# Band attention regrouped from single heads to head pairs: schedule, PSUM use order, score buffers, value products and their evacuation

A Trainium2 kernel in raw Bass, reviewed for correctness before it was run.

## The reference

~~~python
import jax, jax.numpy as jnp
from jax import lax
import numpy as np
D_MODEL = 1024
BATCH = 1
SEQ = 512
DEPTH = 2
DEC_BATCH = 1
DEC_SEQ = 32
PAST_LEN = 256
CHUNK = 64
D_MIX = D_MODEL
A_HEADS = 4
A_DV = (D_MIX // 2) // A_HEADS
A_DK = A_DV // 2
A_RANK = 16
A_TAU = 16.0
A_QK = A_HEADS * A_DK
A_VW = A_HEADS * A_DV
B_HEADS = 8
B_HD = (D_MIX // 2) // B_HEADS
B_W = B_HEADS * B_HD
B_LEFT_CHUNKS = 8
B_LEFT = B_LEFT_CHUNKS * CHUNK
REL_CLIP = 128
SPLITS = (A_QK, A_QK, A_VW, A_RANK, A_VW, B_W, B_W, B_W)
N_IN = A_QK + A_QK + A_VW + A_RANK + A_VW + B_W + B_W + B_W
D_FF = 2816
EPS = 1e-6
kernel_name = "hybrid_gla_chunkband_streaming_step"
def rmsnorm(x, g):
    x32 = x.astype(jnp.float32)
    y = x32 * lax.rsqrt(jnp.mean(x32 * x32, axis=-1, keepdims=True) + EPS)
    return (y * g.astype(jnp.float32)).astype(x.dtype)
def swiglu(h, wg, wu, wd):
    return (jax.nn.silu(h @ wg) * (h @ wu)) @ wd
def project(h, w_in, w_alpha, b_alpha):
    B, T, _ = h.shape
    z = h @ w_in
    offs = []
    acc = 0
    for s in SPLITS[:-1]:
        acc += s
        offs.append(acc)
    aq, ak, av, ag, ar, bq, bk, bv = jnp.split(z, offs, axis=-1)
    log_a = jax.nn.log_sigmoid((ag @ w_alpha + b_alpha).astype(jnp.float32)) / A_TAU
    hd = lambda t, n: t.reshape(B, T, n, -1)
    return (hd(aq, A_HEADS), hd(ak, A_HEADS), hd(av, A_HEADS), hd(log_a, A_HEADS), ar,
            hd(bq, B_HEADS), hd(bk, B_HEADS), hd(bv, B_HEADS))
def gla_chunked(q, k, v, log_a, s0):
    B, T, H, DK = q.shape
    DV = v.shape[-1]
    c = min(CHUNK, T)
    n = T // c
    f32 = jnp.float32
    q = q.astype(f32).reshape(B, n, c, H, DK) * (DK ** -0.5)
    k = k.astype(f32).reshape(B, n, c, H, DK)
    vv = v.astype(f32).reshape(B, n, c, H, DV)
    b = jnp.cumsum(log_a.astype(f32).reshape(B, n, c, H, DK), axis=2)
    b_last = b[:, :, -1:]
    q_dec = q * jnp.exp(b)
    scores = jnp.einsum('bnihd,bnjhd->bnhij', q_dec, k * jnp.exp(-b))
    causal = jnp.tril(jnp.ones((c, c), dtype=bool))
    scores = jnp.where(causal, scores, 0.0)
    o_intra = jnp.einsum('bnhij,bnjhv->bnihv', scores, vv)
    u = jnp.einsum('bnjhd,bnjhv->bnhdv', k * jnp.exp(b_last - b), vv)
    decay = jnp.exp(b_last[:, :, 0])
    def step(s, inp):
        d, du = inp
        return d[..., None] * s + du, s
    s_final, s_prev = lax.scan(step, s0.astype(f32),
                               (jnp.moveaxis(decay, 1, 0), jnp.moveaxis(u, 1, 0)))
    s_prev = jnp.moveaxis(s_prev, 0, 1)
    o_inter = jnp.einsum('bnihd,bnhdv->bnihv', q_dec, s_prev)
    o = (o_intra + o_inter).reshape(B, T, H, DV).astype(v.dtype)
    return o, s_final
def rel_bias(table, rel):
    return table[:, jnp.clip(rel, -REL_CLIP, REL_CLIP) + REL_CLIP]
def attend(q, k, v, bias, valid):
    s = jnp.einsum('bihd,bjhd->bhij', q, k).astype(jnp.float32) * (q.shape[-1] ** -0.5)
    s = s + bias[None].astype(jnp.float32)
    if valid is not None:
        s = jnp.where(valid, s, -1e30)
    p = jax.nn.softmax(s, axis=-1).astype(v.dtype)
    return jnp.einsum('bhij,bjhd->bihd', p, v)
def band_attn_prompt(q, k, v, bias_table):
    B, T, H, D = q.shape
    n = T // CHUNK
    KB = B_LEFT + CHUNK
    pad = ((0, 0), (B_LEFT, 0), (0, 0), (0, 0))
    kp = jnp.pad(k, pad)
    vp = jnp.pad(v, pad)
    rel = jnp.arange(CHUNK)[:, None] - jnp.arange(KB)[None, :] + B_LEFT
    bias = rel_bias(bias_table, rel)
    def one_chunk(ci):
        start = ci * CHUNK
        qc = lax.dynamic_slice_in_dim(q, start, CHUNK, axis=1)
        kc = lax.dynamic_slice_in_dim(kp, start, KB, axis=1)
        vc = lax.dynamic_slice_in_dim(vp, start, KB, axis=1)
        valid = (start - B_LEFT + jnp.arange(KB)) >= 0
        return attend(qc, kc, vc, bias, valid[None, :])
    out = lax.map(one_chunk, jnp.arange(n))
    return jnp.moveaxis(out, 0, 1).reshape(B, T, H, D)
def band_attn_sample(q, k, v, ck, cv, bias_table):
    T = q.shape[1]
    W = ck.shape[1]
    kk = jnp.concatenate([ck.astype(k.dtype), k], axis=1)
    vv = jnp.concatenate([cv.astype(v.dtype), v], axis=1)
    rel = jnp.arange(T)[:, None] - jnp.arange(W + T)[None, :] + W
    return attend(q, kk, vv, rel_bias(bias_table, rel), None)
def merge(o_gla, r, gla_norm, o_att, attn_norm, w_out):
    B, T = o_gla.shape[:2]
    g = rmsnorm(o_gla, gla_norm).reshape(B, T, A_VW) * jax.nn.silu(r)
    a = rmsnorm(o_att, attn_norm).reshape(B, T, B_W)
    return jnp.concatenate([g, a], axis=-1) @ w_out
def setup_inputs(seed: int = 0) -> dict:
    key = jax.random.key(seed)
    ks = jax.random.split(key, 24)
    nrm = lambda k, shape, scale: jax.random.normal(k, shape, jnp.float32) * scale
    W = min(B_LEFT, PAST_LEN)
    return {
        "x_prompt": nrm(ks[0], (BATCH, SEQ, D_MODEL), 1.0),
        "x_sample": nrm(ks[1], (DEC_BATCH, DEC_SEQ, D_MODEL), 1.0),
        "state_gla": nrm(ks[2], (DEPTH, DEC_BATCH, A_HEADS, A_DK, A_DV), 1.0),
        "cache_k": nrm(ks[3], (DEPTH, DEC_BATCH, W, B_HEADS, B_HD), 1.0),
        "cache_v": nrm(ks[4], (DEPTH, DEC_BATCH, W, B_HEADS, B_HD), 1.0),
        "norm_ffn1": 1.0 + nrm(ks[5], (DEPTH, D_MODEL), 0.02),
        "w_ffn1_gate": nrm(ks[6], (DEPTH, D_MODEL, D_FF), D_MODEL ** -0.5),
        "w_ffn1_up": nrm(ks[7], (DEPTH, D_MODEL, D_FF), D_MODEL ** -0.5),
        "w_ffn1_down": nrm(ks[8], (DEPTH, D_FF, D_MODEL), D_FF ** -0.5),
        "norm_mix": 1.0 + nrm(ks[9], (DEPTH, D_MODEL), 0.02),
        "w_in": nrm(ks[10], (DEPTH, D_MODEL, N_IN), D_MODEL ** -0.5),
        "w_alpha": nrm(ks[11], (DEPTH, A_RANK, A_QK), A_RANK ** -0.5),
        "b_alpha": nrm(ks[12], (DEPTH, A_QK), 0.1),
        "gla_norm": 1.0 + nrm(ks[13], (DEPTH, A_DV), 0.02),
        "attn_bias": nrm(ks[14], (DEPTH, B_HEADS, 2 * REL_CLIP + 1), 0.5),
        "attn_norm": 1.0 + nrm(ks[15], (DEPTH, B_HD), 0.02),
        "w_out": nrm(ks[16], (DEPTH, D_MIX, D_MODEL), D_MIX ** -0.5),
        "norm_ffn2": 1.0 + nrm(ks[17], (DEPTH, D_MODEL), 0.02),
        "w_ffn2_gate": nrm(ks[18], (DEPTH, D_MODEL, D_FF), D_MODEL ** -0.5),
        "w_ffn2_up": nrm(ks[19], (DEPTH, D_MODEL, D_FF), D_MODEL ** -0.5),
        "w_ffn2_down": nrm(ks[20], (DEPTH, D_FF, D_MODEL), D_FF ** -0.5),
        "final_norm": 1.0 + nrm(ks[21], (D_MODEL,), 0.02),
    }
def reference(x_prompt, x_sample, state_gla, cache_k, cache_v,
              norm_ffn1, w_ffn1_gate, w_ffn1_up, w_ffn1_down,
              norm_mix, w_in, w_alpha, b_alpha, gla_norm, attn_bias, attn_norm, w_out,
              norm_ffn2, w_ffn2_gate, w_ffn2_up, w_ffn2_down, final_norm):
    hp, hs = x_prompt, x_sample
    Bp = hp.shape[0]
    Wp = min(B_LEFT, hp.shape[1])
    gla_p, k_p, v_p, gla_s, k_s, v_s = [], [], [], [], [], []
    for l in range(DEPTH):
        hp = hp + 0.5 * swiglu(rmsnorm(hp, norm_ffn1[l]), w_ffn1_gate[l], w_ffn1_up[l], w_ffn1_down[l])
        hs = hs + 0.5 * swiglu(rmsnorm(hs, norm_ffn1[l]), w_ffn1_gate[l], w_ffn1_up[l], w_ffn1_down[l])
        aq, ak, av, la, ar, bq, bk, bv = project(rmsnorm(hp, norm_mix[l]), w_in[l], w_alpha[l], b_alpha[l])
        s0 = jnp.zeros((Bp, A_HEADS, A_DK, A_DV), jnp.float32)
        og, sp = gla_chunked(aq, ak, av, la, s0)
        oa = band_attn_prompt(bq, bk, bv, attn_bias[l])
        hp = hp + merge(og, ar, gla_norm[l], oa, attn_norm[l], w_out[l])
        gla_p.append(sp)
        k_p.append(bk[:, -Wp:])
        v_p.append(bv[:, -Wp:])
        aq, ak, av, la, ar, bq, bk, bv = project(rmsnorm(hs, norm_mix[l]), w_in[l], w_alpha[l], b_alpha[l])
        og, ss = gla_chunked(aq, ak, av, la, state_gla[l])
        oa = band_attn_sample(bq, bk, bv, cache_k[l], cache_v[l], attn_bias[l])
        hs = hs + merge(og, ar, gla_norm[l], oa, attn_norm[l], w_out[l])
        gla_s.append(ss)
        k_s.append(bk)
        v_s.append(bv)
        hp = hp + 0.5 * swiglu(rmsnorm(hp, norm_ffn2[l]), w_ffn2_gate[l], w_ffn2_up[l], w_ffn2_down[l])
        hs = hs + 0.5 * swiglu(rmsnorm(hs, norm_ffn2[l]), w_ffn2_gate[l], w_ffn2_up[l], w_ffn2_down[l])
    y_prompt = rmsnorm(hp, final_norm)
    y_sample = rmsnorm(hs, final_norm)
    return (y_prompt, y_sample,
            jnp.stack(gla_p), jnp.stack(k_p), jnp.stack(v_p),
            jnp.stack(gla_s), jnp.stack(k_s), jnp.stack(v_s))
_drawn_inputs = setup_inputs
def setup_inputs(seed=0):
    import zlib
    import numpy as np
    out = dict(_drawn_inputs(seed))
    spreads = {}
    factors = {'norm_ffn1': 3.46,
     'gla_norm': 18.368,
     'attn_norm': 11.804,
     'norm_ffn2': 6.444,
     'final_norm': 7.512}
    for name, (base, spread) in spreads.items():
        noise = np.random.default_rng([zlib.crc32(name.encode()), seed]).standard_normal(out[name].shape)
        drawn = base * np.exp(spread * noise) if base else spread * noise
        out[name] = __import__('jax').numpy.asarray(drawn.astype(out[name].dtype))
    for name, factor in factors.items():
        out[name] = (out[name] * factor).astype(out[name].dtype)
    return out
~~~

## The kernel before

This version passed the check below.

Parts that the change does not touch are left out, as marked.

~~~python
from contextlib import ExitStack
import concourse.bass as bass
from concourse import mybir
from concourse.alu_op_type import AluOpType as ALU
f32 = mybir.dt.float32
f32r = mybir.dt.float32r
i32 = mybir.dt.int32
ACT = mybir.ActivationFunctionType
AX = mybir.AxisListType
P = 128
DEPTH = 2
D_MODEL = 1024
D_FF = 2816
SEQ, DEC = 512, 32
T = SEQ + DEC
HALF = T // 2
KT = D_MODEL // P
FT = D_FF // P
FINAL_DVE = KT - 2
GROUPS = [(0, 3), (3, 7), (7, 11)]
BLOCKS = FT
SUB = 4 * P
CH = 64
A_HEADS, A_DK, A_DV, RANK = 4, 64, 128, 16
B_HEADS, HD = 8, 64
CACHE = 256
NKEY = CACHE + T
REL = 128
BAND = 512
EXT = BAND + P
TAU = 16.0
EPS = 1e-6
NEG = -1e30
TT = [(tt * P, P) for tt in range(SEQ // P)] + [(SEQ, DEC)]
NTT = len(TT)
DOWN_UNITS = len(GROUPS) * KT
IN_UNITS = 1 + 8 + 1 + 4 + 12
MIX = DOWN_UNITS
ALPHA = MIX + 9
SIDE = ALPHA + 1
SIDE_UNITS = [("v", j) for j in range(4)] + [(c, j) for j in range(4) for c in "qk"] + [("r", j) for j in range(4)]
OUT = MIX + IN_UNITS
FFN2 = OUT + KT
UNITS = FFN2 + DOWN_UNITS
assert UNITS % 2 == 0
ITEMS = [(qt, 2 * j + par) for j in range(B_HEADS // 2) for qt in range(NTT) for par in range(2)]
PAIR_ITEMS = 2 * NTT
def schedule():
    at = {}
    def spread(steps, first, end):
        for n, step in enumerate(steps):
            slot = first + n * (end - first) // len(steps)
            at.setdefault((slot // KT, slot % KT), []).append(step)
    for tt in range(NTT):
        at[(0, 2 + tt)] = [("AVT", tt)]
        at[(7, 1 + tt)] = [("V", tt), ("A_SUMS", tt)]
    gla = []
    for t in range(NTT + 1):
        gla += [("KT", t), ("AT", t)] * (t < NTT) + [("O", t - 1)] * (t >= 1) + [("U", t)] * (t < NTT)
    spread(gla, 3 * KT + 3, 7 * KT)
    spread([("ITEM", n) for n in range(len(ITEMS) + 2)], 8 * KT + 2, 16 * KT - 6)
    at[(15, 4)] = [("MERGE", 0)]
    at[(15, 5)] = [("MERGE", 1)]
    return at
SCHEDULE = schedule()
ORDER = [step for slot in sorted(SCHEDULE) for step in SCHEDULE[slot]]
SQ_STEPS = 2 * KT - 3
MERGE = [4, 5, 6, 0, 1, 2, 3, 7]
PAIRED = [0, 4, 1, 5, 2, 6, 3, 7]
STRAIGHT = list(range(KT))
EVENS_FIRST = [0, 2, 4, 6, 1, 3, 5, 7]
X_SUMS = DOWN_UNITS + KT + DOWN_UNITS
PRODUCTS = ["a11", "a12", "s1", "s2", "s4", "s3", "a22"]
BANK = {"a11": "A", "a12": "B", "s1": "C", "s2": "A", "s4": "C", "s3": "A", "a22": "D"}
TAKEN = ["a11", "s1", "s2", "a22"]
IN_ORDER = [(p, kk) for p in PRODUCTS for kk in range(4)]
FIRST_ORDER = ([(p, kk) for p in ("a11", "a12", "s1") for kk in range(3)] + [(p, 3) for p in ("a11", "a12", "s1")] + [("s2", kk) for kk in range(3)] + [("a22", kk) for kk in range(3)]
# ... lines 78 to 97 left out
RAW_ORDER = raw_order()
RAW_POS = {what: n for n, what in enumerate(RAW_ORDER)}
def steps_of(unit, k=None):
    return [s for kk in (range(KT) if k is None else [k]) for s in SCHEDULE.get((unit, kk), [])]
VECTORS = {"g1": (DEPTH + 1) * KT, "gm": DEPTH * KT, "g2": DEPTH * KT, "ggla": DEPTH, "gatt": DEPTH, "balpha": 2 * DEPTH}
# ... lines 103 to 114 left out
def encoder_step(nc, xT, bias_rev, vectors,
# ... lines 116 to 118 left out
    with ctx:
        def sb(name, shape, dt=f32, scope=ctx):
            return scope.enter_context(nc.sbuf_tensor(name, shape, dt))
        def sem(name):
            return ctx.enter_context(nc.semaphore(name))
# ... lines 124 to 129 left out
        S = sb("S", [P, T])
# ... lines 131 to 174 left out
            eb = sb("eb", [P, 2, T], f32, gla_scope)
            av = sb("av", [P, NTT, 512], f32, gla_scope)
            kend = sb("kend", [P, NTT, 256], f32, gla_scope)
            st = sb("st", [P, 2, SEQ // CH + 1, A_DV], f32, gla_scope)
            st_s = sb("st_s", [P, 2, 2, A_DV], f32, gla_scope)
            atm = sb("atm", [P, 2, 2, 2, P], f32, gla_scope)
        bv = sb("bv", [P, NTT, 512])
        cv = sb("cv", [P, CACHE // P, 512])
        bt = sb("bt", [P, B_HEADS, BAND])
        sc = sb("sc", [P, 2, BAND])
        pt = sb("pt", [P, 2, BAND])
        oB = sb("oB", [P, NTT, 512])
        nmax = sb("nmax", [P, NTT, B_HEADS])
        rsum = sb("rsum", [P, NTT, B_HEADS])
        rinv = sb("rinv", [P, NTT, B_HEADS])
        first_squares = [ev[:, 1, n, :] for n in range(2)] + [tk[:, 1, n, :, :].rearrange("p a b -> p (a b)") for n in range(2)]
        first_squares += [tmp[:, 0, :], tmp[:, 1, :], sil[:, :], sq_tmp[:, :]]
        unit_hi, unit_lo = wh + [yh], wl + [yl]
        squares_out = tmp[:, :, :].rearrange("p a t -> p (a t)")
        pu = [ctx.enter_context(nc.psum_tensor(f"pu{s}", [P, 2, 512], f32)) for s in range(2)]
        px = [ctx.enter_context(nc.psum_tensor(f"px{s}", [P, 2, 512], f32)) for s in range(2)]
        skew = nc.dram_tensor("skew", [DEPTH, B_HEADS, P, BAND], f32, kind="Internal").ap()
        ext_dram = nc.dram_tensor("ext_dram", [DEPTH * B_HEADS, EXT], f32, kind="Internal").ap()
        def bank(n):
            return px[(n % 4) // 2][:, n % 2, :]
        def pair(s, side=None):
# ... lines 201 to 266 left out
        OUTS = 4 * 16
        uses = []
        for kind, n in ORDER:
            if kind == "AT" or kind == "O":
                uses += [(kind, n, 0), (kind, n, 1)]
            elif kind == "U":
                uses += [("U", n, c) for c in range(2 if n < NTT - 1 else 1)]
            elif kind in ("MERGE", "A_SUMS"):
                pass
            elif kind == "ITEM":
                uses += [("SC", n)] * (n < len(ITEMS)) + [("PV", n - 2)] * (n >= 2) + [("PT", n - 1)] * (1 <= n <= len(ITEMS))
            else:
                uses.append((kind, n))
        use_no = {u: n for n, u in enumerate(uses)}
        pe_out = Signal(sem("pe_out"), uses)
        act_free = Signal(sem("act_free"), [u for u in uses if u[0] in ("AVT", "O", "V", "PT", "PV")])
        dve_free = Signal(sem("dve_free"), [u for u in uses if u[0] in ("KT", "AT", "SC")])
        state_made = Signal(sem("state_made"), [(tt, c, t) for tt in range(NTT)
                                                for c in range(2 if tt < NTT - 1 else 1) for t in range(2)])
        z_free = Signal(sem("z_free"), [("side", k) for k in MERGE[:-1]] + [("out", k) for k in EVENS_FIRST[:-1]])
# ... lines 287 to 321 left out
        def wait_left(engine, layer, u):
# ... lines 323 to 325 left out
            elif u in act_free.at:
                wait_for(engine, act_free, layer, u)
            else:
                wait_for(engine, dve_free, layer, u)
# ... lines 330 to 410 left out
        def _(pool):
# ... lines 412 to 457 left out
            for layer in range(0, DEPTH):
                U = layer * UNITS
# ... lines 460 to 520 left out
        def _(pe):
# ... lines 522 to 602 left out
            def down(f, g):
                i0, i1 = GROUPS[g]
                tiles = 2 * (i1 - i0)
                U = down_unit(f, g, 0)
                side = sides(f, g)[0]
                pe.wait_ge(quad_made, 2 * (first_block(f, g) + tiles - 2) + 2)
                for lo, hi in ((0, tiles - 2), (tiles - 2, tiles)):
                    for s in range(2):
# ... lines 611 to 616 left out
                        if hi == tiles:
                            mm.then_inc(unit_done, 1)
                for n in range(2, KT):
                    products(U + n, n % 3, tiles, hh, hl, out=side[n % 2])
            def ffn(f):
                for g, (i0, i1) in enumerate(GROUPS):
# ... lines 623 to 625 left out
                    down(f, g)
            def use(layer, u):
                n = use_no[u]
                if n >= 4:
                    wait_left(pe, layer, uses[n - 4])
                return bank(n)
            def transposes(layer, u, blocks, rows_in, rows_out):
                out = use(layer, u)
                for n, b in enumerate(blocks):
                    mm = pe.transpose(out[0:rows_out, n * rows_in:(n + 1) * rows_in], b, ident[0:rows_in, 0:rows_in])
                mm.then_inc(*pe_out.of(u))
            pe.wait_ge(const_made, 11)
            for layer in range(0, DEPTH):
# ... lines 639 to 647 left out
                for t, dst in ((0, pu[1]), (1, px[0])):
                    for a in range(2):
                        for n, (w, z) in enumerate(((wh, agh), (wh, agl), (wl, agh))):
                            mm = pe.matmul(dst[:, a, 0:HALF], w[1][0:RANK, t * P:(t + 1) * P],
                                           z[:, a * HALF:(a + 1) * HALF], start=(n == 0), stop=(n == 2))
                mm.then_inc(unit_done, 1)
                def forget_gate_left():
                    pe.wait_ge(evacuated, layer * UNITS + (ALPHA + 3))
                def gla_added(tt):
                    wait_for(pe, act_free, layer, ("AVT", tt))
                    wait_for(pe, dve_free, layer, ("KT", tt))
                    for c in range(2 if tt < NTT - 1 else 1):
                        j = slice(c * CH, c * CH + (CH if tt < NTT - 1 else DEC))
                        out = use(layer, ("U", tt, c))
                        for h in range(A_HEADS):
                            d = slice(A_DK * (h % 2), A_DK * (h % 2) + A_DK)
                            col = (h // 2) * P
                            mm = pe.matmul(out[d, col:col + A_DV], kend[j, tt, h * A_DK:(h + 1) * A_DK],
                                           av[j, tt, h * A_DV:(h + 1) * A_DV], start=True, stop=True)
                        mm.then_inc(*pe_out.of(("U", tt, c)))
                def gla_scores(tt):
                    t0, rows = TT[tt]
                    for par in range(2):
                        d = slice(A_DK * par, A_DK * par + A_DK)
                        out = use(layer, ("AT", tt, par))
                        for t in range(2):
                            mm = pe.matmul(out[0:rows, t * P:t * P + rows], kinv[d, t, t0:t0 + rows],
                                           aqkT[d, t, t0:t0 + rows], start=True, stop=True)
                        mm.then_inc(*pe_out.of(("AT", tt, par)))
                def gla_out(tt):
                    t0, rows = TT[tt]
# ... lines 679 to 683 left out
                    for par in range(2):
                        d = slice(A_DK * par, A_DK * par + A_DK)
                        out = use(layer, ("O", tt, par))
                        wait_for(pe, dve_free, layer, ("AT", tt, par))
                        for t in range(2):
                            h = 2 * t + par
# ... lines 690 to 693 left out
                            for c in range(2 if tt < NTT - 1 else 1):
                                i = slice(c * CH, c * CH + (CH if tt < NTT - 1 else DEC))
                                before = st[d, t, 2 * tt + c, :] if tt < NTT - 1 else st_s[d, t, 0, :]
                                mm = pe.matmul(out[i, cols], aqkT[d, t, t0 + i.start:t0 + i.stop], before,
                                               start=False, stop=True, skip_group_check=True)
                        mm.then_inc(*pe_out.of(("O", tt, par)))
                def item_scores(n):
                    qt, h = ITEMS[n]
                    t0, rows = TT[qt]
# ... lines 703 to 711 left out
                    for at, key, cols in spans:
                        mm = pe.matmul(out[0:rows, at:at + cols], bqT[d, h // 2, t0:t0 + rows],
                                       bkT[d, h // 2, key:key + cols], start=True, stop=True)
                    mm.then_inc(*pe_out.of(("SC", n)))
                def item_transposes(n):
                    qt, h = ITEMS[n]
                    rows = TT[qt][1]
                    out = use(layer, ("PT", n))
                    wait_for(pe, exp_done, layer, (qt, h))
                    tiles = [(kt * P, P) for kt in range(qt + 1)] if qt < NTT - 1 else [(0, P), (P, P), (2 * P, DEC)]
                    for kt, (c0, nk) in enumerate(tiles):
                        mm = pe.transpose(out[0:nk, kt * P:kt * P + rows], sc[0:rows, n % 2, c0:c0 + nk],
                                          ident[0:rows, 0:rows])
                    mm.then_inc(*pe_out.of(("PT", n)))
                def item_values(n):
                    qt, h = ITEMS[n]
                    rows = TT[qt][1]
                    if n == 0:
                        wait_for(pe, act_free, layer, ("V", NTT - 1))
                        pe.wait_ge(cv_loaded, 16 * layer + 16)
                    out = use(layer, ("PV", n))
                    wait_for(pe, act_free, layer, ("PT", n))
                    if qt < NTT - 1:
                        vs = [(P, bv[0:P, kt, h * HD:(h + 1) * HD]) for kt in range(qt + 1)]
                    else:
                        vs = [(P, cv[0:P, kt, h * HD:(h + 1) * HD]) for kt in range(2)]
                        vs += [(DEC, bv[0:DEC, NTT - 1, h * HD:(h + 1) * HD])]
                    for kt, (nk, v) in enumerate(vs):
                        mm = pe.matmul(out[0:rows, 0:HD], pt[0:nk, n % 2, kt * P:kt * P + rows], v,
                                       start=(kt == 0), stop=(kt == len(vs) - 1))
                    mm.then_inc(*pe_out.of(("PV", n)))
                def merge(n):
                    k = MERGE[n]
                    o, j = (oA, k) if k < 4 else (oB, k - 4)
                    if n == 0:
                        for u in uses[-4:]:
                            wait_left(pe, layer, u)
                    wait_for(pe, normed, layer, ("A", NTT - 1) if k < 4 else ("B", j))
                    for tt, (t0, rows) in enumerate(TT):
                        mm = pe.transpose(px[n % 2][:, t0 // BAND, t0 % BAND:t0 % BAND + rows],
                                          o[0:rows, tt, j * P:(j + 1) * P], ident[0:rows, 0:rows])
                    mm.then_inc(*merged.of(k))
                def step(kind, n):
                    if kind == "MERGE":
# ... lines 756 to 766 left out
                        t0, rows = TT[n]
                        transposes(layer, ("KT", n), [aqkT[:, 2 + t, t0:t0 + rows] for t in range(2)], P, rows)
                    elif kind == "AT":
                        gla_scores(n)
                    elif kind == "U":
                        gla_added(n)
                    elif kind == "O":
                        gla_out(n)
                    else:
                        if n < len(ITEMS):
                            item_scores(n)
                        if n >= 2:
                            item_values(n - 2)
                        if 1 <= n <= len(ITEMS):
                            item_transposes(n - 1)
                for b in range(len(SIDE_UNITS)):
                    def before_k(k):
                        for kind, n in steps_of(b, k):
                            step(kind, n)
                    last = b == len(SIDE_UNITS) - 1
                    products(layer * UNITS + (SIDE + b), b % 2, KT, zh, zl, before_k,
                             order=MERGE if last else None, freed="side" if last else None)
                def first_out(n):
                    k = MERGE[n]
# ... lines 791 to 794 left out
                for n in range(len(MERGE) - 1):
# ... lines 796 to 798 left out
                    first_out(n)
                first_out(len(MERGE) - 1).then_inc(unit_done, 1)
                products(layer * UNITS + OUT + 1, 1, KT, zh, zl)
                for i in range(1, KT // 2 - 1):
# ... lines 803 to 810 left out
        def _(act):
# ... lines 812 to 817 left out
            def norm_hi(m, gain, wait):
                wait()
                act.activation(zh[:, m, :], x[:, m, :], ACT.Copy, scale=gain).then_inc(zh_ready, 1)
            def rms_of(norm):
                act.wait_ge(stats_done, norm + 1)
                for a, sums in enumerate(sums_in(norm)):
                    act.activation(S[:, a * HALF:(a + 1) * HALF], sums, ACT.Sqrt, bias=eps[:, :],
                                   scale=1.0 / D_MODEL).then_inc(rms_ready, 1)
            def last_square(m):
                act.activation(sil[:, :], x[:, m, :], ACT.Square).then_inc(sq_made, 1)
            def x_split(b):
# ... lines 829 to 832 left out
                elif n:
                    act.wait_ge(unit_done, RAW_ORDER[n - 2][1] + 3)
                act.activation(wh[0][:, :], raw[n % 2][:, :], ACT.Copy).then_inc(x_hi, 1)
            def v_split(b):
                n = RAW_POS["block", b]
# ... lines 838 to 841 left out
                act.wait_ge(v_made, b + 1)
                act.activation(wh[1][:, :], raw_v[:, :], ACT.Copy).then_inc(v_hi, 1)
            def y_split(b):
                if b:
                    act.wait_ge(prod_done, product(b - 1, "s3"))
                act.wait_ge(y_summed[b % 2], 16 * (b // 2 + 1))
                act.activation(yh[:, :], raw_y[b % 2][:, :, :].rearrange("p t c -> p (t c)"), ACT.Copy).then_inc(y_hi, 1)
            def q_split(b):
                if b:
                    act.wait_ge(prod_done, product(b - 1, "a22"))
                act.wait_ge(q_loaded[b % 2], 16 * (b // 2 + 1))
                act.activation(qh[:, :], raw_q[b % 2][:, :], ACT.Copy).then_inc(q_hi, 1)
            def stage(f, kk, gain):
                zf = staged(f, kk)
# ... lines 856 to 859 left out
                if f == 2 and kk:
                    act.wait_ge(zt_lo, 4 * f + kk)
                act.activation(zf[:, 0:8:7, :], two(x[:, kk, :]), ACT.Copy, scale=gain(kk)).then_inc(z_staged, 1)
                if f:
                    act.wait_ge(x_summed, x_sum(f // 2 * 3 + f % 2 * 2, 2 * kk + 1))
                else:
                    act.wait_ge(x_loaded[kk + 4], 16)
                act.activation(zf[:, 1:6:4, :], two(x[:, kk + 4, :]), ACT.Copy, scale=gain(kk + 4)).then_inc(z_staged, 1)
            def b_split(f, kk):
                act.wait_ge(z_part, 4 * f + kk + 1)
                act.activation(zxh[:, :, kk, :], staged(f, kk)[:, 0:3, :], ACT.Copy).then_inc(zb_hi, 1)
            def t_split(f, kk):
                act.wait_ge(z_made, 2 * (4 * f + kk) + 2)
                act.activation(combined(zh)[:, :, kk, :], staged(f, kk)[:, 3:7, :], ACT.Copy).then_inc(zt_hi, 1)
            def copy_out(b, p, dst):
                bc, ad = block_banks(b)
                src = {"A": ad[:, 0, 0:HALF], "C": bc[:, 1, 0:HALF], "D": ad[:, 1, 0:HALF]}[BANK[p]]
                act.wait_ge(prod_done, product(b, p))
                act.activation(dst, src, ACT.Copy, scale=-1.0 if p == "s1" else 1.0).then_inc(taken, 1)
            def block_end(b):
                if b % 2 == 0:
                    act.wait_ge(scaled, b // 2 + 1)
                    act.activation(ev[:, 0, :, :], ev[:, 0, :, :], ACT.Silu).then_inc(silu_ready, 1)
                else:
# ... lines 884 to 886 left out
                    if i == i0 and f + i:
                        act.wait_ge(unit_done, down_unit(f, [i0 for i0, _ in GROUPS].index(i0), 0) + 2)
                    act.activation(hh[:, 2 * (i - i0):2 * (i - i0) + 2, :], ev[:, 1, :, :], ACT.Copy).then_inc(hid_hi, 1)
            def block(b, begins, after):
                part = tk[:, b % 2, :, :, :]
# ... lines 892 to 915 left out
            def run_split(b, n):
# ... lines 917 to 920 left out
                act.wait_ge(prod_done, product(b, ("a12", "s4", "s3")[n]))
                act.activation(unit_hi[n][:, 0:columns], raw_of(("unit", U))[:, 0:columns], ACT.Copy).then_inc(hi_ready, 1)
            def down(f, g):
                U, columns = down_unit(f, g, 0), 2 * (GROUPS[g][1] - GROUPS[g][0]) * P
# ... lines 925 to 988 left out
            for layer in range(0, DEPTH):
                ffn(2 * layer)
                U = layer * UNITS
                rms_of(3 * layer + 1)
                split_hi(U + MIX + 2, 0, KT * P)
                act.wait_ge(evacuated, U + MIX + 3)
                act.activation(agh[:, :], agf[:, :], ACT.Copy).then_inc(*act_gate.of("ag_hi"))
                for i in range(0, 3):
                    for j in range(2):
# ... lines 998 to 1003 left out
                wait_for(act, act_gate, layer, "abs")
                act.activation(tmp[:, :, :], tmp[:, :, :], ACT.Exp, scale=-1.0).then_inc(*act_gate.of("exp_abs"))
                wait_for(act, act_gate, layer, "exp_abs")
                act.activation(tmp[:, :, :], tmp[:, :, :], ACT.Ln, bias=1.0).then_inc(*act_gate.of("softplus"))
                for tt, (t0, rows) in enumerate(TT):
                    wait_for(act, pe_out, layer, ("AVT", tt))
                    act.activation(av[0:rows, tt, :], bank(use_no[("AVT", tt)])[0:rows, :], ACT.Copy)\
                        .then_inc(*act_free.of(("AVT", tt)))
                wait_for(act, dve_gate, layer, "scan1")
                act.activation(eb[:, :, :], tmp[:, :, :], ACT.Exp, scale=1.0 / TAU).then_inc(*act_gate.of("exp"))
                act.activation(kinv[:, :, :], tmp[:, :, :], ACT.Exp, scale=-1.0 / TAU).then_inc(*act_gate.of("expinv"))
                split_hi(U + ALPHA + 3, 0, KT * P)
                wait_for(act, dve_gate, layer, "end1")
                act.activation(la[:, :, :], la[:, :, :], ACT.Exp, scale=1.0 / TAU).then_inc(*act_gate.of("expend"))
                split_hi(U + ALPHA + 4, 1, KT * P)
                def item_exp(n):
                    qt, h = ITEMS[n]
                    rows = TT[qt][1]
                    nk = P * (qt + 1) if qt < NTT - 1 else CACHE + DEC
                    wait_for(act, dve_free, layer, ("SC", n))
                    act.activation(sc[0:rows, n % 2, 0:nk], sc[0:rows, n % 2, 0:nk], ACT.Exp, scale=-1.0,
                                   bias=nmax[0:rows, qt, h:h + 1],
                                   accum_out=rsum[0:rows, qt, h:h + 1]).then_inc(*exp_done.of((qt, h)))
                def item_probs(n):
                    qt = ITEMS[n][0]
                    wait_for(act, pe_out, layer, ("PT", n))
                    if n >= 2:
                        wait_for(act, pe_out, layer, ("PV", n - 2))
                    src = bank(use_no[("PT", n)])
                    if qt < NTT - 1:
                        act.activation(pt[:, n % 2, 0:P * (qt + 1)], src[:, 0:P * (qt + 1)], ACT.Copy)\
                            .then_inc(*act_free.of(("PT", n)))
                    else:
                        s3 = src.rearrange("p (k t) -> p k t", t=P)
                        d3 = pt[:, n % 2, :].rearrange("p (k t) -> p k t", t=P)
                        act.activation(d3[:, 0:2, 0:DEC], s3[:, 0:2, 0:DEC], ACT.Copy)
                        act.activation(d3[0:DEC, 2, 0:DEC], s3[0:DEC, 2, 0:DEC], ACT.Copy)\
                            .then_inc(*act_free.of(("PT", n)))
                def item_out(n):
                    qt, h = ITEMS[n]
                    rows = TT[qt][1]
                    if n == 0:
                        wait_for(act, pool_ready, layer, "zero_oB")
                    wait_for(act, rinv_made, layer, (qt, h))
                    wait_for(act, pe_out, layer, ("PV", n))
                    act.activation(oB[0:rows, qt, h * HD:(h + 1) * HD], bank(use_no[("PV", n)])[0:rows, 0:HD], ACT.Copy,
                                   scale=rinv[0:rows, qt, h:h + 1]).then_inc(*act_free.of(("PV", n)))
                def step(kind, n):
                    if kind == "O":
                        rows = TT[n][1]
                        o4 = oA[0:rows, n, :].rearrange("p (t a d) -> p t a d", t=2, a=2)
                        for par in range(2):
                            u = ("O", n, par)
                            wait_for(act, pe_out, layer, u)
                            act.activation(o4[:, :, par, :], bank(use_no[u])[0:rows, 0:2 * A_DV].rearrange(
                                "p (t d) -> p t d", t=2), ACT.Copy).then_inc(*act_free.of(u))
                    elif kind == "V":
                        rows = TT[n][1]
                        if n == 0:
                            act.wait_ge(outs, OUTS * layer + 32)
                        wait_for(act, pe_out, layer, ("V", n))
                        act.activation(bv[0:rows, n, :], bank(use_no[("V", n)])[0:rows, :], ACT.Copy)\
                            .then_inc(*act_free.of(("V", n)))
                    elif kind == "ITEM":
                        if n >= 2:
                            item_out(n - 2)
                        if n < len(ITEMS):
                            item_exp(n)
                        if 1 <= n <= len(ITEMS):
                            item_probs(n - 1)
                for b in range(2, len(SIDE_UNITS)):
                    for kind, n in steps_of(b):
                        step(kind, n)
                    if b == len(SIDE_UNITS) - 1:
                        act.wait_ge(evacuated, U + (OUT + 1))
                        act.activation(arT[:, 0:3, :], arT[:, 0:3, :], ACT.Silu).then_inc(*act_gate.of("silu_r"))
                    else:
                        split_hi(U + (SIDE + 2 + b), b % 2, KT * P)
                for n, k in enumerate(MERGE):
                    if k < 4:
                        wait_for(act, gated, layer, k)
                        act.activation(zh[:, k, :], tmp[:, n % 2, :], ACT.Copy).then_inc(*mix_hi.of(k))
                    else:
                        wait_for(act, merged, layer, k)
# ... lines 1088 to 1125 left out
        def _(dve):
# ... lines 1127 to 1312 left out
            for layer in range(0, DEPTH):
                ffn(2 * layer)
                U = layer * UNITS
# ... lines 1316 to 1360 left out
                def gla_scores(tt):
# ... lines 1362 to 1364 left out
                    for par in range(2):
                        u = ("AT", tt, par)
                        wait_for(dve, pe_out, layer, u)
                        if tt >= 2:
                            wait_for(dve, pe_out, layer, ("O", tt - 2, par))
                        src = bank(use_no[u])[0:rows, 0:2 * P].rearrange("p (t i) -> p t i", t=2)
                        dve.copy_predicated(atm[0:rows, tt % 2, par, :, 0:rows], causal[0:rows, :, 0:rows].bitcast(i32),
                                            src[:, :, 0:rows]).then_inc(*dve_free.of(u))
                def gla_state(tt):
# ... lines 1374 to 1378 left out
                    for c in range(1 if sample else 2):
                        n = 2 * tt + c
                        end = T - 1 if sample else n * CH + CH - 1
                        wait_for(dve, pe_out, layer, ("U", tt, c))
                        if not sample and n > 0:
                            wait_for(dve, state_made, layer, (tt, 0, 1) if c else (tt - 1, 1, 1))
# ... lines 1385 to 1388 left out
                                                     in1=bank(use_no[("U", tt, c)])[:, t * P:t * P + A_DV],
                                                     op0=ALU.mult, op1=ALU.add).then_inc(*state_made.of((tt, c, t)))
                def item_bias(n):
                    qt, h = ITEMS[n]
                    rows = TT[qt][1]
                    nk, at = (P * (qt + 1), BAND - P * (qt + 1)) if qt < NTT - 1 else (CACHE + DEC, P)
                    if n % PAIR_ITEMS == 0:
                        wait_for(dve, pool_ready, layer, ("bias", h // 2))
                    wait_for(dve, pe_out, layer, ("SC", n))
                    if n >= 2:
                        wait_for(dve, pe_out, layer, ("PT", n - 2))
                    dve.tensor_tensor_reduce(out=sc[0:rows, n % 2, 0:nk], in0=bank(use_no[("SC", n)])[0:rows, 0:nk],
                                             in1=bt[0:rows, h, at:at + nk], scale=-HD ** -0.5, scalar=3e38,
                                             op0=ALU.add, op1=ALU.min, accum_out=nmax[0:rows, qt, h:h + 1])\
                        .then_inc(*dve_free.of(("SC", n)))
                def item_inverse(n):
                    qt, h = ITEMS[n]
                    rows = TT[qt][1]
                    wait_for(dve, exp_done, layer, (qt, h))
                    dve.reciprocal(rinv[0:rows, qt, h:h + 1], rsum[0:rows, qt, h:h + 1]).then_inc(*rinv_made.of((qt, h)))
                def head_sum(key, o, out):
                    n = head_sums.index(key)
                    cols = out.shape[1]
                    if n >= 8:
                        wait_for(dve, summed, layer, head_sums[n - 8])
                    dve.tensor_tensor_reduce(out=squares_out[0:rows_of(key), (n % 8) * P:(n % 8) * P + o.shape[1]], in0=o,
                                             in1=o, scale=1.0, scalar=0.0, op0=ALU.mult, op1=ALU.add,
                                             accum_out=out).then_inc(*summed.of(key))
                def rows_of(key):
                    return TT[key[1]][1]
                def item_sum(n):
                    qt, h = ITEMS[n]
                    rows = TT[qt][1]
                    wait_for(dve, act_free, layer, ("PV", n))
                    head_sum(("B", qt, h), oB[0:rows, qt, h * HD:(h + 1) * HD],
                             ssq[0:rows, qt, A_HEADS + h:A_HEADS + h + 1])
                def a_norm(tt):
                    rows = TT[tt][1]
                    wait_for(dve, rr_made, layer, ("rr", "A"))
                    o3 = oA[0:rows, tt, :].rearrange("p (h d) -> p h d", h=A_HEADS)
                    f = rr[0:rows, tt, 0:A_HEADS].unsqueeze(2).to_broadcast([rows, A_HEADS, A_DV])
                    dve.tensor_tensor(o3, o3, f, ALU.mult).then_inc(*normed.of(("A", tt)))
                def pair_norm(j):
                    wait_for(dve, rr_made, layer, ("rr", ("B", j)))
                    o = oB[:, :, j * P:(j + 1) * P].rearrange("p n (h d) -> p n h d", h=2)
                    f = rr[:, :, A_HEADS + 2 * j:A_HEADS + 2 * j + 2].unsqueeze(3).to_broadcast([P, NTT, 2, HD])
                    dve.tensor_tensor(o, o, f, ALU.mult).then_inc(*normed.of(("B", j)))
                def step(kind, n):
                    if kind == "KT":
                        rows = TT[n][1]
                        wait_for(dve, pe_out, layer, ("KT", n))
                        dve.tensor_copy(kend[0:rows, n, :], bank(use_no[("KT", n)])[0:rows, 0:256])\
                            .then_inc(*dve_free.of(("KT", n)))
                    elif kind == "AT":
                        gla_scores(n)
                    elif kind == "U":
                        gla_state(n)
                    elif kind == "A_SUMS":
                        rows = TT[n][1]
                        wait_for(dve, act_free, layer, ("O", n, 1))
                        for h in range(A_HEADS):
                            head_sum(("A", n, h), oA[0:rows, n, h * A_DV:(h + 1) * A_DV], ssq[0:rows, n, h:h + 1])
                    elif kind == "ITEM":
                        if n < len(ITEMS):
                            item_bias(n)
                        if 1 <= n <= len(ITEMS):
                            item_inverse(n - 1)
                        if n >= 3:
                            item_sum(n - 3)
                        if 5 <= n < 5 + 2 * NTT and n % 2:
                            a_norm((n - 5) // 2)
                        if n > PAIR_ITEMS and n < len(ITEMS) and n % PAIR_ITEMS == 6:
                            pair_norm(n // PAIR_ITEMS - 1)
                where = {"v": (vT, 0), "q": (bqT, 0), "k": (bkT, CACHE), "r": (arT, 0)}
                for b, (what, j) in enumerate(SIDE_UNITS):
                    if b < 2:
                        continue
                    for kind, n in steps_of(b):
                        step(kind, n)
                    dst, at = where[what]
                    if b < len(SIDE_UNITS) - 1:
                        project(U + (SIDE + b), b % 2, dst[:, j, at:at + T], KT * P)
# ... lines 1471 to 1483 left out
                    wait_for(dve, mix_hi, layer, k)
                    if k < 4:
                        wait_for(dve, gated, layer, k)
                        dve.tensor_tensor(zl[:, k, :], tmp[:, n % 2, :], zh[:, k, :].bitcast(f32),
                                          ALU.subtract).then_inc(*mix_ready.of(k))
                    else:
                        dve.scalar_tensor_tensor(out=zl[:, k, :], in0=across(px[n % 2]),
                                                 scalar=gatt[:, bass.ds(layer, 1)], in1=zh[:, k, :].bitcast(f32),
                                                 op0=ALU.mult, op1=ALU.subtract).then_inc(*mix_ready.of(k))
                item_sum(len(ITEMS) - 1)
                lo_part(0)
                lo_part(1)
                project(U + (OUT - 1), 1, arT[:, 3, :], KT * P)
                lo_part(2)
                pair_norm(3)
                gate(3)
                for n in range(3, 7):
                    if n < 6:
                        gate(n + 1)
# ... lines 1503 to 1536 left out
_OUTS = {"yT": (D_MODEL, T), "gla_prompt": (DEPTH, 2, P, A_DV), "gla_sample": (DEPTH, 2, P, A_DV),
         "new_kT": (DEPTH, 512, T), "new_vT": (DEPTH, 512, T)}
def kernel(x_prompt, x_sample, state_gla, cache_k, cache_v,
# ... lines 1540 to 1578 left out
    args = {n: nc.dram_tensor(f"in_{n}", arrays[f"in_{n}"].shape, f32, kind="ExternalInput").ap() for n in ins}
    outs = {n: nc.dram_tensor(f"out_{n}", s, f32, kind="ExternalOutput").ap() for n, s in _OUTS.items()}
# ... lines 1581 to 1590 left out
~~~

## The change

The change makes the pipeline step of the band attention a pair of heads of one query tile instead of a single head. There are now 22 `PAIR` steps in place of 42 `ITEM` steps, and the two value products of a pair share one PSUM bank and one signal. Inside a step the PE runs the oldest work first: values of pair n-2, transposes of pair n-1, then scores of pair n. The score buffer grows from two slots to four so that two whole pairs can be in flight, which leaves more time between dependent engines and costs fewer waits.

~~~diff
--- before.py
+++ after.py
@@ -44,8 +44,9 @@
 UNITS = FFN2 + DOWN_UNITS
 assert UNITS % 2 == 0
 ITEMS = [(qt, 2 * j + par) for j in range(B_HEADS // 2) for qt in range(NTT) for par in range(2)]
 PAIR_ITEMS = 2 * NTT
+PAIRS = len(ITEMS) // 2
 def schedule():
     at = {}
     def spread(steps, first, end):
         for n, step in enumerate(steps):
@@ -57,9 +58,9 @@
     gla = []
     for t in range(NTT + 1):
         gla += [("KT", t), ("AT", t)] * (t < NTT) + [("O", t - 1)] * (t >= 1) + [("U", t)] * (t < NTT)
     spread(gla, 3 * KT + 3, 7 * KT)
-    spread([("ITEM", n) for n in range(len(ITEMS) + 2)], 8 * KT + 2, 16 * KT - 6)
+    spread([("PAIR", m) for m in range(PAIRS + 2)], 8 * KT + 2, 16 * KT - 6)
     at[(15, 4)] = [("MERGE", 0)]
     at[(15, 5)] = [("MERGE", 1)]
     return at
 SCHEDULE = schedule()
@@ -180,9 +181,9 @@
             atm = sb("atm", [P, 2, 2, 2, P], f32, gla_scope)
         bv = sb("bv", [P, NTT, 512])
         cv = sb("cv", [P, CACHE // P, 512])
         bt = sb("bt", [P, B_HEADS, BAND])
-        sc = sb("sc", [P, 2, BAND])
+        sc = sb("sc", [P, 4, BAND])
         pt = sb("pt", [P, 2, BAND])
         oB = sb("oB", [P, NTT, 512])
         nmax = sb("nmax", [P, NTT, B_HEADS])
         rsum = sb("rsum", [P, NTT, B_HEADS])
@@ -272,10 +273,11 @@
             elif kind == "U":
                 uses += [("U", n, c) for c in range(2 if n < NTT - 1 else 1)]
             elif kind in ("MERGE", "A_SUMS"):
                 pass
-            elif kind == "ITEM":
-                uses += [("SC", n)] * (n < len(ITEMS)) + [("PV", n - 2)] * (n >= 2) + [("PT", n - 1)] * (1 <= n <= len(ITEMS))
+            elif kind == "PAIR":
+                uses += [("PV", n - 2)] * (n >= 2) + [("PT", 2 * n - 2), ("PT", 2 * n - 1)] * (1 <= n <= PAIRS)
+                uses += [("SC", 2 * n), ("SC", 2 * n + 1)] * (n < PAIRS)
             else:
                 uses.append((kind, n))
         use_no = {u: n for n, u in enumerate(uses)}
         pe_out = Signal(sem("pe_out"), uses)
@@ -719,28 +721,30 @@
                     out = use(layer, ("PT", n))
                     wait_for(pe, exp_done, layer, (qt, h))
                     tiles = [(kt * P, P) for kt in range(qt + 1)] if qt < NTT - 1 else [(0, P), (P, P), (2 * P, DEC)]
                     for kt, (c0, nk) in enumerate(tiles):
-                        mm = pe.transpose(out[0:nk, kt * P:kt * P + rows], sc[0:rows, n % 2, c0:c0 + nk],
+                        mm = pe.transpose(out[0:nk, kt * P:kt * P + rows], sc[0:rows, n % 4, c0:c0 + nk],
                                           ident[0:rows, 0:rows])
                     mm.then_inc(*pe_out.of(("PT", n)))
-                def item_values(n):
-                    qt, h = ITEMS[n]
+                def pair_values(m):
+                    qt = ITEMS[2 * m][0]
                     rows = TT[qt][1]
-                    if n == 0:
+                    if m == 0:
                         wait_for(pe, act_free, layer, ("V", NTT - 1))
                         pe.wait_ge(cv_loaded, 16 * layer + 16)
-                    out = use(layer, ("PV", n))
-                    wait_for(pe, act_free, layer, ("PT", n))
-                    if qt < NTT - 1:
-                        vs = [(P, bv[0:P, kt, h * HD:(h + 1) * HD]) for kt in range(qt + 1)]
-                    else:
-                        vs = [(P, cv[0:P, kt, h * HD:(h + 1) * HD]) for kt in range(2)]
-                        vs += [(DEC, bv[0:DEC, NTT - 1, h * HD:(h + 1) * HD])]
-                    for kt, (nk, v) in enumerate(vs):
-                        mm = pe.matmul(out[0:rows, 0:HD], pt[0:nk, n % 2, kt * P:kt * P + rows], v,
-                                       start=(kt == 0), stop=(kt == len(vs) - 1))
-                    mm.then_inc(*pe_out.of(("PV", n)))
+                    out = use(layer, ("PV", m))
+                    for par in range(2):
+                        h = ITEMS[2 * m + par][1]
+                        wait_for(pe, act_free, layer, ("PT", 2 * m + par))
+                        if qt < NTT - 1:
+                            vs = [(P, bv[0:P, kt, h * HD:(h + 1) * HD]) for kt in range(qt + 1)]
+                        else:
+                            vs = [(P, cv[0:P, kt, h * HD:(h + 1) * HD]) for kt in range(2)]
+                            vs += [(DEC, bv[0:DEC, NTT - 1, h * HD:(h + 1) * HD])]
+                        for kt, (nk, v) in enumerate(vs):
+                            mm = pe.matmul(out[0:rows, par * HD:(par + 1) * HD], pt[0:nk, par, kt * P:kt * P + rows], v,
+                                           start=(kt == 0), stop=(kt == len(vs) - 1))
+                    mm.then_inc(*pe_out.of(("PV", m)))
                 def merge(n):
                     k = MERGE[n]
                     o, j = (oA, k) if k < 4 else (oB, k - 4)
                     if n == 0:
@@ -772,14 +776,16 @@
                         gla_added(n)
                     elif kind == "O":
                         gla_out(n)
                     else:
-                        if n < len(ITEMS):
-                            item_scores(n)
                         if n >= 2:
-                            item_values(n - 2)
-                        if 1 <= n <= len(ITEMS):
-                            item_transposes(n - 1)
+                            pair_values(n - 2)
+                        if 1 <= n <= PAIRS:
+                            item_transposes(2 * n - 2)
+                            item_transposes(2 * n - 1)
+                        if n < PAIRS:
+                            item_scores(2 * n)
+                            item_scores(2 * n + 1)
                 for b in range(len(SIDE_UNITS)):
                     def before_k(k):
                         for kind, n in steps_of(b, k):
                             step(kind, n)
@@ -1020,16 +1026,16 @@
                     qt, h = ITEMS[n]
                     rows = TT[qt][1]
                     nk = P * (qt + 1) if qt < NTT - 1 else CACHE + DEC
                     wait_for(act, dve_free, layer, ("SC", n))
-                    act.activation(sc[0:rows, n % 2, 0:nk], sc[0:rows, n % 2, 0:nk], ACT.Exp, scale=-1.0,
+                    act.activation(sc[0:rows, n % 4, 0:nk], sc[0:rows, n % 4, 0:nk], ACT.Exp, scale=-1.0,
                                    bias=nmax[0:rows, qt, h:h + 1],
                                    accum_out=rsum[0:rows, qt, h:h + 1]).then_inc(*exp_done.of((qt, h)))
                 def item_probs(n):
                     qt = ITEMS[n][0]
                     wait_for(act, pe_out, layer, ("PT", n))
                     if n >= 2:
-                        wait_for(act, pe_out, layer, ("PV", n - 2))
+                        wait_for(act, pe_out, layer, ("PV", n // 2 - 1))
                     src = bank(use_no[("PT", n)])
                     if qt < NTT - 1:
                         act.activation(pt[:, n % 2, 0:P * (qt + 1)], src[:, 0:P * (qt + 1)], ACT.Copy)\
                             .then_inc(*act_free.of(("PT", n)))
@@ -1038,17 +1044,20 @@
                         d3 = pt[:, n % 2, :].rearrange("p (k t) -> p k t", t=P)
                         act.activation(d3[:, 0:2, 0:DEC], s3[:, 0:2, 0:DEC], ACT.Copy)
                         act.activation(d3[0:DEC, 2, 0:DEC], s3[0:DEC, 2, 0:DEC], ACT.Copy)\
                             .then_inc(*act_free.of(("PT", n)))
-                def item_out(n):
-                    qt, h = ITEMS[n]
-                    rows = TT[qt][1]
-                    if n == 0:
+                def pair_out(m):
+                    if m == 0:
                         wait_for(act, pool_ready, layer, "zero_oB")
-                    wait_for(act, rinv_made, layer, (qt, h))
-                    wait_for(act, pe_out, layer, ("PV", n))
-                    act.activation(oB[0:rows, qt, h * HD:(h + 1) * HD], bank(use_no[("PV", n)])[0:rows, 0:HD], ACT.Copy,
-                                   scale=rinv[0:rows, qt, h:h + 1]).then_inc(*act_free.of(("PV", n)))
+                    wait_for(act, pe_out, layer, ("PV", m))
+                    for par in range(2):
+                        qt, h = ITEMS[2 * m + par]
+                        rows = TT[qt][1]
+                        wait_for(act, rinv_made, layer, (qt, h))
+                        copy = act.activation(oB[0:rows, qt, h * HD:(h + 1) * HD],
+                                              bank(use_no[("PV", m)])[0:rows, par * HD:(par + 1) * HD], ACT.Copy,
+                                              scale=rinv[0:rows, qt, h:h + 1])
+                    copy.then_inc(*act_free.of(("PV", m)))
                 def step(kind, n):
                     if kind == "O":
                         rows = TT[n][1]
                         o4 = oA[0:rows, n, :].rearrange("p (t a d) -> p t a d", t=2, a=2)
@@ -1063,15 +1072,17 @@
                             act.wait_ge(outs, OUTS * layer + 32)
                         wait_for(act, pe_out, layer, ("V", n))
                         act.activation(bv[0:rows, n, :], bank(use_no[("V", n)])[0:rows, :], ACT.Copy)\
                             .then_inc(*act_free.of(("V", n)))
-                    elif kind == "ITEM":
+                    elif kind == "PAIR":
                         if n >= 2:
-                            item_out(n - 2)
-                        if n < len(ITEMS):
-                            item_exp(n)
-                        if 1 <= n <= len(ITEMS):
-                            item_probs(n - 1)
+                            pair_out(n - 2)
+                        if 1 <= n <= PAIRS:
+                            item_probs(2 * n - 2)
+                            item_probs(2 * n - 1)
+                        if n < PAIRS:
+                            item_exp(2 * n)
+                            item_exp(2 * n + 1)
                 for b in range(2, len(SIDE_UNITS)):
                     for kind, n in steps_of(b):
                         step(kind, n)
                     if b == len(SIDE_UNITS) - 1:
@@ -1394,11 +1405,11 @@
                     nk, at = (P * (qt + 1), BAND - P * (qt + 1)) if qt < NTT - 1 else (CACHE + DEC, P)
                     if n % PAIR_ITEMS == 0:
                         wait_for(dve, pool_ready, layer, ("bias", h // 2))
                     wait_for(dve, pe_out, layer, ("SC", n))
-                    if n >= 2:
-                        wait_for(dve, pe_out, layer, ("PT", n - 2))
-                    dve.tensor_tensor_reduce(out=sc[0:rows, n % 2, 0:nk], in0=bank(use_no[("SC", n)])[0:rows, 0:nk],
+                    if n >= 4:
+                        wait_for(dve, pe_out, layer, ("PT", n - 4))
+                    dve.tensor_tensor_reduce(out=sc[0:rows, n % 4, 0:nk], in0=bank(use_no[("SC", n)])[0:rows, 0:nk],
                                              in1=bt[0:rows, h, at:at + nk], scale=-HD ** -0.5, scalar=3e38,
                                              op0=ALU.add, op1=ALU.min, accum_out=nmax[0:rows, qt, h:h + 1])\
                         .then_inc(*dve_free.of(("SC", n)))
                 def item_inverse(n):
@@ -1418,9 +1429,9 @@
                     return TT[key[1]][1]
                 def item_sum(n):
                     qt, h = ITEMS[n]
                     rows = TT[qt][1]
-                    wait_for(dve, act_free, layer, ("PV", n))
+                    wait_for(dve, act_free, layer, ("PV", n // 2))
                     head_sum(("B", qt, h), oB[0:rows, qt, h * HD:(h + 1) * HD],
                              ssq[0:rows, qt, A_HEADS + h:A_HEADS + h + 1])
                 def a_norm(tt):
                     rows = TT[tt][1]
@@ -1447,19 +1458,22 @@
                         rows = TT[n][1]
                         wait_for(dve, act_free, layer, ("O", n, 1))
                         for h in range(A_HEADS):
                             head_sum(("A", n, h), oA[0:rows, n, h * A_DV:(h + 1) * A_DV], ssq[0:rows, n, h:h + 1])
-                    elif kind == "ITEM":
-                        if n < len(ITEMS):
-                            item_bias(n)
-                        if 1 <= n <= len(ITEMS):
-                            item_inverse(n - 1)
+                    elif kind == "PAIR":
+                        if 1 <= n <= PAIRS:
+                            item_inverse(2 * n - 2)
+                            item_inverse(2 * n - 1)
                         if n >= 3:
-                            item_sum(n - 3)
-                        if 5 <= n < 5 + 2 * NTT and n % 2:
-                            a_norm((n - 5) // 2)
-                        if n > PAIR_ITEMS and n < len(ITEMS) and n % PAIR_ITEMS == 6:
-                            pair_norm(n // PAIR_ITEMS - 1)
+                            item_sum(2 * n - 6)
+                            item_sum(2 * n - 5)
+                        if n < PAIRS:
+                            item_bias(2 * n)
+                            item_bias(2 * n + 1)
+                        if 3 <= n < 3 + NTT:
+                            a_norm(n - 3)
+                        if n > NTT and n < PAIRS and n % NTT == NTT - 1:
+                            pair_norm(n // NTT - 1)
                 where = {"v": (vT, 0), "q": (bqT, 0), "k": (bkT, CACHE), "r": (arT, 0)}
                 for b, (what, j) in enumerate(SIDE_UNITS):
                     if b < 2:
                         continue
@@ -1489,8 +1503,9 @@
                     else:
                         dve.scalar_tensor_tensor(out=zl[:, k, :], in0=across(px[n % 2]),
                                                  scalar=gatt[:, bass.ds(layer, 1)], in1=zh[:, k, :].bitcast(f32),
                                                  op0=ALU.mult, op1=ALU.subtract).then_inc(*mix_ready.of(k))
+                item_sum(len(ITEMS) - 2)
                 item_sum(len(ITEMS) - 1)
                 lo_part(0)
                 lo_part(1)
                 project(U + (OUT - 1), 1, arT[:, 3, :], KT * P)
~~~

## The check

The check is the build for the chip, then a run in the instruction-level simulator with its race detector on. The run must end, and the outputs must be finite and agree with the reference within bounds. The ways it can end:

A. it passes
B. a data race: two accesses to the same memory (SBUF, PSUM or DRAM) that nothing orders, a PSUM bank conflict among them
C. a semaphore race: a wait that different increments can meet, or an increment or clear that is not ordered with a wait and can change what the wait sees
D. deadlock or hang: instructions wait on each other for ever, whether the build finds the cycle, the simulator stops, or the run times out
E. NaN or inf turns up in an output or on the way
F. wrong values: finite, but they differ from the reference by more than the check allows
G. a read of memory that was never written or still holds another tile's data, or an access out of bounds
H. the build refuses the kernel: no space, an operand or instruction that the hardware rules do not allow, or a check of the builder such as low-precision accumulation
I. the chip stops the program with an error

## The review, before the run

The main risk is a mismatch between the order of `uses` and the order in which engines increment `pe_out`, `act_free` and `dve_free`. Next come reuse of `sc`, `pt` and the four `px` banks, and last the SBUF layout.

**Signal order.** For `PAIR` n, `uses` lists PV(n-2), PT(2n-2), PT(2n-1), SC(2n), SC(2n+1).
- The PE runs `pair_values(n - 2)`, two `item_transposes`, two `item_scores`: the same order.
- ACT increments `act_free` for PV(n-2), PT(2n-2), PT(2n-1): the same order.
- DVE increments `dve_free` for SC(2n), SC(2n+1), and `rinv_made` in item order; ACT's `exp_done` is in item order too.
- The steps end correctly. PAIR 20 has PV18, PT38, PT39; PAIR 21 has PV19.

**PSUM banks.** The steady state is five uses per step over four banks, so the use four back is:
- PV(n-2): PT(2n-4)
- PT(2n-2): PT(2n-3)
- PT(2n-1): SC(2n-2)
- SC(2n): SC(2n-1)
- SC(2n+1): PV(n-2) of the same step

The last is the tightest. The PE waits inside step n for ACT's `pair_out(n - 2)`, which is ACT's first work of step n. It needs PV(n-2), already issued, and `rinv` from DVE step n-1. There is no cycle. `merge` waits on `uses[-4:]` = PV18, PT38, PT39, PV19, which cover all four banks.

**Shared PV bank.** Head 0 writes columns 0–63 and stops its group before head 1 starts on columns 64–127. The second start clears only written-bits, not data (the Trainium skill, PSUM page), and nothing accumulates onto head 0 afterwards. ACT reads after the one `pe_out` increment, on head 1's last matmul. Only the second copy in `pair_out` carries an increment; the two copies in `item_probs` for the sample tile already rely on that.

**`sc`, four slots.** `item_bias(n)` waits for PT(n-4), which itself waited for `exp_done`, so the DVE write follows both the ACT and the PE accesses. All three users index `n % 4`.

**`pt`, two slots.** `item_probs(n)` waits for PV(n//2-1): items 2 and 3 wait for PV0, the last reader of both slots. `pair_values` reads slot `par`, which equals item % 2.

**Deadlock over steps.** DVE step n needs ACT's exps and `pair_out(n-3)` from step n-1, and PE's scores from step n. ACT step n needs PE's PV and PT and DVE's bias of step n. Every edge points to an earlier step or to earlier work in the same step. Steps fall in units 8 to 14, the last at slot 119, before `MERGE` at 124.

**Norms.** `item_sum` covers 0–37 in the loop and 38, 39 after it, in `head_sums` order. `a_norm` runs at steps 3–7. `pair_norm` runs at steps 9, 14, 19 for j = 0, 1, 2; at step 9 sums reach item 13 and item 9 is needed. The order of `normed` is unchanged. Bias waits still land on items 0, 10, 20, 30.

**Numerics and shapes.** Operands per head are unchanged; slices fit.

**Least trusted: the memory layout.** `sc` grows by 4096 bytes per partition. `bv` to `rinv` are allocated after `gla_scope` closes, so they appear to reuse its bytes, and `pt`, `oB` and the statistics move 4 KiB up. Writes to `sc` and `pt` are safe: they follow V's evacuation, which waits `outs, OUTS * layer + 32`, and the PE's finished GLA work. The pool's `zero_oB` and the FFN buffers are not visible. A new overlap that nothing orders would be a race, and a full SBUF a build refusal. The six visible GLA tensors take 35072 bytes; `oB` moves from offset 38912 to 43008. That does not prove safety.

A 0.66, B 0.11, C 0.02, D 0.06, E 0.01, F 0.03, G 0.02, H 0.08, I 0.01

Forecast: A

## The result

The version passed the check. It also gave the right result on a Trainium2 chip.

## Which parts matter

Each of these was run through the same check:

- the change without its part at lines 723 to 1024 (from `mm = pe.transpose(out[0:nk, kt * P:kt * P + rows], sc[0:rows, n % 2, c`) of the kernel before: was refused by the build ("AssertionError: (('SC', 2), ('PT', 1)) /   line 787, in before_k: step(kind, n) /   line 779, in step: item_scores(n)")

## Why

**Use order.** `use_no`, `pe_out`, `act_free` and `dve_free` are all built from `uses`, so each engine must produce its signals in list order. The `PAIR` part of the changed list opens with SC0, SC1 (step 0), then PT0, PT1, SC2, SC3 (step 1).

The run with lines 723 to 1024 left as before decides this point. There the PE keeps one head per step: step 0 gives `item_scores(0)`, step 1 gives `item_scores(1)` and `item_transposes(0)`, and step 2 begins with `item_scores(2)`. That is SC0, SC1, PT0, SC2, while the list has PT1 fourth. The build stopped with `(('SC', 2), ('PT', 1))` from `item_scores(n)`, which is that mismatch. The builder therefore appears to check increments against the list; the class `Signal` itself is in lines left out. In the full change the PE branch issues PV, PT, PT, SC, SC, exactly as listed.

**Banks.** `use` waits for `uses[n - 4]`. With five uses a step, the tightest case is SC(2n+1), which takes the bank of PV(n-2) from the same step. In code order ACT's `pair_out(n - 2)` comes first in its step n. It needs PV(n-2), which the PE issues earlier in step n, and reciprocals that DVE made in step n-1. The PE's wait can end. Had ACT run `item_exp(2 * n + 1)` before `pair_out(n - 2)`, a cycle would arise: the exp needs that score, the score needs the bank, and the bank needs the copy behind the exp. Not run.

**Two heads in one bank.** `par * HD:(par + 1) * HD` gives disjoint columns, and the loop over `par` encloses the loop over `kt`. Head 0's sum is finished before head 1's `start=(kt == 0)`. The Trainium skill's page "PSUM — Partial Sum Buffer" says a starting matmul clears the written-bits of the whole bank on its quadrants but leaves the data. With the two loops exchanged, head 0's second key tile would overwrite its partial sum instead of adding to it. Not run.

**`sc`.** DVE writes slot `n % 4` after `wait_for(dve, pe_out, layer, ("PT", n - 4))`. The PE's transposes of item n-4 followed that item's `exp_done`, so the one wait covers both earlier users. Bias, exp and transposes all use `n % 4`. A single place left at `n % 2` would use another item's slot for each item whose `n % 4` is 2 or 3. Not run on its own.

**`pt`.** ACT writes slot `n % 2` after `("PV", n // 2 - 1)`. Items 2m and 2m+1 thus wait for pair m-1, whose matmuls read both slots. An `n // 2` there would wait on a product that itself needs this copy. Not run.

**`oB`.** Only the second copy in `pair_out` carries the `act_free` increment, and `item_sum` waits for `("PV", n // 2)`. The kernel before already signalled only the second of two ACT copies in `item_probs`, and it passed.

**The tail.** DVE's last step, 21, sums items 36 and 37. The added `item_sum(len(ITEMS) - 2)` and the old line after it cover 38 and 39. `merge` waits on `uses[-4:]`, now PV18, PT38, PT39, PV19, which are the last users of all four banks.

**Not settled.** The scopes that fix SBUF offsets are in lines left out, so the overlap of the larger `sc` with earlier tensors is covered only by the simulator pass and the chip run. Apart from the order of uses, no single wait was tested by removing it. Nothing shown says whether the change is faster.

## On a chip

A simulator run executes one interleaving of engines, though the race detector also looks for accesses that nothing orders, and the Trainium skill's PSUM page says that chip hardware neither arbitrates colliding bank accesses nor guards the accumulation bits. The run on a Trainium2 chip also gave the right result, which supports the bank reuse and the shared value bank; that other timings behave the same rests on the waits and the program order in the code.

## The review in hindsight

The forecast was right. The step that decided it was comparing `uses` with each engine's step body, signal by signal, then working out the use four back for all five uses of a step. The run with a part left out, refused at the PE's first step out of list order, fits a build that holds the code to this order.

The review ranked a signal mismatch first but did not foresee that the build would refuse one, because `Signal` is in lines left out. Its largest remaining doubt, the SBUF layout, likewise hung on lines left out.

## What to carry to other kernels

When the unit of a software pipeline changes, compare the list that numbers buffers and signals with the issue order of every engine, step by step, including the first and last steps. Then recompute each reuse distance: which use is N banks back, and whether its release comes from work placed before anything that depends on the new use. When two accumulation groups share a PSUM bank on the same partitions, keep them sequential and on disjoint columns, since a starting matmul clears written-bits but not data. Check too that no other engine touches that bank on those partitions until the last matmul of both has completed, unless waits order it against the matmuls of both. A build-time check of signal order, as the refused run suggests this kernel has, can catch a half-made regrouping before any simulation, where the regrouping changes that order.
